# A change to a kernel

A Trainium2 kernel in raw Bass. Each change is traced through the code before it is run; then its result is given, and at the end why.

## The inputs

From the reference program:

~~~python
D_MODEL = 1024
BATCH = 1
SEQ = 256
DEPTH = 1
N_MIXERS = 4
EPS = 1e-6
CONV_WIDTH = 31
HGRN_EXPAND = 128
HGRN_HEADS = D_MODEL // HGRN_EXPAND
HGRN_CHUNK = 64
POOL_WINDOWS = (2, 4, 8, 16)
POOL_GROUPS = len(POOL_WINDOWS)
POOL_DIM = D_MODEL // POOL_GROUPS
SB_HEADS = 16
SB_HEAD_DIM = D_MODEL // SB_HEADS
SB_BLOCK = 128
MOE_GROUPS = 4
MOE_EXPERTS_PER_GROUP = 8
MOE_EXPERTS = MOE_GROUPS * MOE_EXPERTS_PER_GROUP
MOE_TOP_K = 2
MOE_HIDDEN = D_MODEL // 2
MOE_BLOCK = 128
DEPTH_2 = 2
N_A = DEPTH_2 // 2
N_B = DEPTH_2 - N_A
H_A = 16
NOPE_A = 64
ROPE_A = 32
V_A = 64
Q_LORA = 768
KV_LORA = 256
WIDTH_A = H_A * V_A
QBLOCK = 128
H_B = 16
HD_B = 64
WIDTH_B = H_B * HD_B
MOBA_BLOCK = 256
MOBA_TOPK = 3
QCHUNK = 8
THETA = 10000.0
LN_EPS = 1e-5
RMS_EPS = 1e-6
ALPHA = (2 * DEPTH_2) ** 0.25
BETA = (8 * DEPTH_2) ** (-0.25)
_drawn_inputs = setup_inputs
def setup_inputs(seed=0):
    out = dict(first_inputs(seed))
    for name, value in second_inputs(seed + 1).items():
        if name != "x":
            out[name + "_2"] = value
    return out
def setup_inputs(seed=0):
    import zlib
    import numpy as np
    out = dict(_drawn_inputs(seed))
    spreads = {}
    factors = {'ada_b': 3.007,
     'norm_mix_g': 5.403,
     'conv_b_in': 8.0,
     'conv_b_dw': 7.356,
     'conv_ln_g': 4.909,
     'conv_ln_b': 6.692,
     'moe_b_rg': 8.0,
     'moe_b_re': 8.0,
     'mla_q_norm_2': 8.0,
     'mla_kv_norm_2': 8.0}
    for name, (base, spread) in spreads.items():
        noise = np.random.default_rng([zlib.crc32(name.encode()), seed]).standard_normal(out[name].shape)
        drawn = base * np.exp(spread * noise) if base else spread * noise
        out[name] = __import__('jax').numpy.asarray(drawn.astype(out[name].dtype))
    for name, factor in factors.items():
        out[name] = (out[name] * factor).astype(out[name].dtype)
    return out
~~~

## The kernel

This version passes the check below. Parts that the changes do not touch are left out, as marked.

~~~python
from contextlib import ExitStack
import numpy as np
import concourse.bass as bass
from concourse import mybir
ALU = mybir.AluOpType
ACT = mybir.ActivationFunctionType
F32 = mybir.dt.float32
I32 = mybir.dt.int32
AX = mybir.AxisListType
P = 128
T = 256
NT = T // P
D = 1024
KD = D // P
TAPS = 31
EXPERTS = 32
GROUPS = 4
PER_GROUP = EXPERTS // GROUPS
CHOICES = GROUPS + EXPERTS
HIDDEN = 512
KF = HIDDEN // P
SLOTS_A = 2 * T
WIN = 64
PADDED = SLOTS_A + WIN
NOWHERE = SLOTS_A
BIG = 1e30
EPS = 1e-6
LN_EPS = 1e-5
ALPHA = 4 ** 0.25
HEADS = 16
NOPE, ROPE = 64, 32
QK = NOPE + ROPE
HD = 64
KQ = 768 // P
KKV = 256 // P
SCALE_A = QK ** -0.5
SCALE_B = HD ** -0.5
SLOT = 4096
RING = 9
RING_C = 7
BODY = 3
LOOPS = EXPERTS // BODY
PEELED = EXPERTS - LOOPS * BODY
PE_TAPS = 7
DIAGS = 8
SPLIT = 640
ROWS_AT = 13
GATES_AT = 13
C_IDENT, C_ONES = 0, P
R_STRICT, R_IOTA = 0, P
R_IOTA32 = R_IOTA
R_IOTA2 = P + SLOTS_A
R_COLS = 2 * P + SLOTS_A
A_MASK, A_COS, A_SIN = 0, T, 2 * T
A_COLS = 3 * T
B_COLS = 2 * T
# ... lines 57 to 59 left out
COL = {}
# ... lines 61 to 67 left out
PAR = _at + TAPS * KD
DW_ROWS = TAPS * KD // 2
def two_blocks(nc, A, out):
    with ExitStack() as ctx:
        def sb(name, shape, dt=F32):
            return ctx.enter_context(nc.sbuf_tensor(name, shape, dt))
        sems = {}
        def sem(name):
            if name not in sems:
                sems[name] = ctx.enter_context(nc.semaphore(name))
            return sems[name]
        R0 = RING * SLOT
        R = R0 + KD * T
        arena = sb("arena", [P, R + 13312])
        consts = sb("consts", [P, 2 * P])
        par = sb("par", [P, PAR])
# ... lines 84 to 87 left out
        ps = [ctx.enter_context(nc.psum_tensor(f"bank{i}", [P, 512], F32)) for i in range(8)]
        def area(off, k, n):
            return arena[:, off:off + k * n].rearrange("p (k n) -> p k n", k=k)
        ident = consts[:, C_IDENT:C_IDENT + P]
        ones = consts[:, C_ONES:C_ONES + P]
        def col(name, j=0):
            return par[:, COL[name] + j:COL[name] + j + 1]
# ... lines 95 to 102 left out
        y = area(R + 8432, KD, T)
        sg = area(R + 10480, 4, T)
        diag = area(R + 11504, DIAGS, P)
        rows = area(R + 12528, 4, P)
        cact = area(R + 13040, KD, 32)
        ada_rows = arena[:, R + 12528:R + 13040]
        std = arena[:, R + 6144:R + 6144 + T]
        scaled = x_tok.rearrange("p a b -> p (a b)").rearrange("p (k n) -> p k n", k=KD)
        h2 = area(R + 4608, KD, T)
        h2_tok = area(R + 6656, NT, D)
        small = arena[:, R + 9216:R + 10240]
        sel = area(R + 10240, NT, SLOTS_A)
        rc = arena[:, R + 12528:R + 12528 + R_COLS]
        wr = arena[:, R + 8704:R + 8704 + KD * CHOICES].rearrange("p (k n) -> p k n", k=KD)
        logit_rows = small[0:CHOICES, 640:640 + T]
        xg = area(R, KD, PADDED)
        xw = [area(R + 4608 + b * KD * WIN, KD, WIN) for b in range(BODY)]
        weighted = [area(R + 6144 + b * NT * P, NT, P) for b in range(BODY)]
        silu_g = arena[0:WIN, R + 6912:R + 6912 + HIDDEN]
        hid = arena[0:WIN, R + 7424:R + 7424 + HIDDEN]
        turned_e = [arena[:, R + 10240 + b * 512:R + 10752 + b * 512] for b in range(BODY)]
        hid_t = [a[:, 0:KF * WIN].rearrange("p (f n) -> p f n", f=KF) for a in turned_e]
        comb = [a[:, KF * WIN:512] for a in turned_e]
        y_e = arena[:, R + 11776:R + 12288]
        qh = area(RING_C * SLOT, HEADS, T)
        kh = area((RING_C + 1) * SLOT, HEADS, T)
        cq = area(R, KQ + KKV, T)
        gate = area(R + 2048, KD, T)
        v = area(R + 4096, NT, D)
        o = area(R + 6144, KD, T)
        sq2 = o
        raw = area(R + 6144, 4, 2 * T)
        prob = area(R + 8192, 4, 3 * P)
        prob_t = area(R + 9728, 4, 3 * P)
        ac = arena[:, R + 11264:R + 11264 + A_COLS]
        std2 = arena[:, R + 12032:R + 12288]
        smin = area(R + 12288, 4, 2)
        ssum = area(R + 12296, 4, 2)
# ... lines 141 to 149 left out
        def slot(s, k=KD, n=512):
            return arena[:, s * SLOT:s * SLOT + k * n].rearrange("p (k n) -> p k n", k=k)
        use, fills, reads = {}, [0] * 8, [0] * 8
        def plan(name, b, readers=1, counted=1):
            use[name] = (b, fills[b], reads[b], reads[b] + readers)
            fills[b] += counted
            reads[b] += readers
# ... lines 157 to 164 left out
            plan(("glu_g", j), 2 * (j % 2) + 1)
        for pair in range(KD // 2):
            plan(("conv", pair), 4 + pair % 2, readers=2, counted=0)
        for g in (1, 2):
            plan(("ada", g), 5 + g)
            plan(("mod", g), g - 1)
        plan("mean1", 6, readers=0)
        plan("var1", 7)
        for j in range(KD):
            plan(("proj1", j), j % 4)
        plan("ms2", 7)
        plan("logit_rows", 4)
        plan("logit", 5)
        for t in range(NT):
            for half in range(2):
                plan(("h2tok", t, half), 2 * t + half)
        plan("rank", 4, 1)
        for j in range(KD):
            plan(("gather", j), j % 4)
        BEFORE_EXPERTS = list(reads)
        for n in range(4):
            plan(("acc", n), 4 + n, readers=2, counted=0)
        plan("ms3", 7)
        for j in range(KQ + KKV):
            plan(("cq", j), j % 4)
        plan("msq", 7)
        plan("mskv", 6)
        plan("krope", 4)
        for j in range(KD // 2):
            plan(("gate", 0, j), j % 4)
        for t in range(NT):
            for n in range(2):
                plan(("v1", t, n), 2 * t + n)
        for g in range(HEADS // 4):
            plan(("kn", g), g % 4, readers=2)
        for g in range(HEADS // 4):
            plan(("qn", g), g % 2, readers=2)
            plan(("qr", g), 2 + g % 2)
        for layer in (0, 1):
# ... lines 204 to 211 left out
            for i in range(HEADS + 3):
                if i < HEADS:
                    plan(("s", layer, i), i % 2)
                if 0 <= i - 2 < HEADS:
                    plan(("pt", layer, i - 2), 2 + i % 2)
                if 0 <= i - 3 and (i - 3) % 2 == 0:
                    plan(("o", layer, (i - 3) // 2), 4 + (i - 3) // 2 % 2)
            for t in range(NT):
# ... lines 220 to 229 left out
        def may_fill(pe, name):
            b, _, before, _ = use[name]
            if before:
                pe.wait_ge(sem(f"bank{b}_read"), before)
            return ps[b]
        def filled(eng, name):
            b, n, _, _ = use[name]
            eng.wait_ge(sem(f"bank{b}_full"), n + 1)
            return ps[b]
        def full(name):
            return sem(f"bank{use[name][0]}_full")
        def read(name):
            return sem(f"bank{use[name][0]}_read")
        def moved(eng, name):
            b, _, _, after = use[name]
            eng.wait_ge(sem(f"bank{b}_read"), after)
        def partly_moved(eng, name, n):
            b, _, before, _ = use[name]
            eng.wait_ge(sem(f"bank{b}_read"), before + n)
        def cols(w, lo, n, k=KD):
            return w[:, lo:lo + n].rearrange("(k p) n -> p k n", p=P)
        chunks = []
        def chunk(name, s, parts, last):
            chunks.append((name, s, parts, last))
# ... lines 254 to 257 left out
        for i, (kind, n) in enumerate(order):
# ... lines 259 to 261 left out
            elif kind == "glu":
                w = arena[:, s * SLOT:(s + 1) * SLOT].rearrange("p (k n) -> p k n", k=KD)
                chunk((kind, n), s, [(w[:, :, 0:256], cols(win, 256 * n, 256)),
                                     (w[:, :, 256:512], cols(win, D + 256 * n, 256))], ("glu_g", 2 * n + 1))
            else:
                chunk((kind, n), s, [(slot(s), cols(A["conv_w_out"][0], 512 * n, 512))], ("proj1", 4 * n + 3))
        CHUNKS_A = len(chunks)
        assert CHUNKS_A % RING == 0
        def next_c():
            return (RING_C - 1 + len(chunks) - CHUNKS_A) % RING_C
# ... lines 272 to 299 left out
        for i, (name, s, parts, _) in enumerate(chunks):
            if i == CHUNKS_A:
                EXPERT_BASE = list(count)
# ... lines 303 to 307 left out
        def arrived(eng, name):
            eng.wait_ge(sem(f"slot{place[name]}"), landed[name])
            return place[name]
        gu_full, silu_done, hid_ready = sem("gate_up_full"), sem("silu_done"), sem("hidden_ready")
        t_full, t_moved = sem("turned_full"), sem("turned_moved")
        y_full, y_moved, win_ready = sem("down_full"), sem("down_moved"), sem("window_ready")
        GU_BANK, Y_BANK, T_BANK = ps[0], ps[1], ps[2]
        ACC = ps[4:8]
        C_T = BODY
        expert_w = [A["moe_w_gate"][0], A["moe_w_up"][0], A["moe_w_down"][0]]
        def overflow(eng):
            eng.wait_ge(sem("table_ready"), 1)
            most = eng.value_load(table[0:1, EXPERTS:EXPERTS + 1], min_val=0, max_val=T)
            return most > WIN
        S_P1, S_P2, S_W1, S_W2 = 1000, 1002, 1004, 1006
        block = ctx.enter_context(nc.Block())
# ... lines 324 to 326 left out
            def load(i):
                _, s, parts, _ = chunks[i]
                for dst, src in parts:
                    sp.dma_start(dst, src).then_inc(sem(f"slot{s}"), 16)
# ... lines 331 to 336 left out
            def load_matrix(e, b, m):
                s = 3 * b + m
                dst = slot(s) if m < 2 else slot(s, KF, D)
                src = expert_w[m][bass.ds(e, 1)].rearrange("e (k p) n -> p (e k) n", p=P)
                sp.dma_start(dst, src).then_inc(sem(f"slot{s}"), 16)
# ... lines 342 to 391 left out
        def _(pool):
# ... lines 393 to 400 left out
                                       ALU.mult, ALU.add).then_inc(sem("diag_ready"), 1)
                    made += 1
            pool.wait_ge(sem("diag_used"), made)
            pool.memset(y_e, 0.0).then_inc(sem("zeros_ready"), 1)
            pool.wait_ge(sem("h2_ready"), KD)
            pool.memset(xg[:, :, SLOTS_A:PADDED], 0.0).then_inc(sem("pad_ready"), 1)
            pool.wait_ge(sem("pad_ready"), 1)
            pool.wait_ge(sem("table_ready"), 1)
            def window(e, r, b, ready):
                place = e if r == 0 else e + (4 + EXPERTS * r)
                ranks = small[:, P * r:P * (r + 1)].rearrange("p (q e) -> p q e", q=2 * NT)
                pool.tensor_copy(own[:, b, :].unsqueeze(2), ranks[:, :, bass.ds(e, 1)]).then_inc(sem("own_ready"), 1)
                pool.wait_ge(sem("own_ready"), e + 1 if r == 0 else e * 3 + (EXPERTS + r))
                at = pool.value_load(table[0:1, bass.ds(place, 1)], min_val=0, max_val=SLOTS_A)
                for t in range(NT):
                    pool.tensor_scalar(weighted[b][:, t, :], rc[:, R_IOTA2:R_IOTA2 + P], own[:, b, t:t + 1],
                                             own[:, b, NT + t:NT + t + 1], ALU.is_equal, ALU.mult)
                if b == 0 and r == 0:
                    for j in range(KD - 4, KD):
                        moved(pool, ("gather", j))
                pool.tensor_copy(xw[b], xg[:, :, bass.ds(at, WIN)]).then_inc(ready, 1)
            with pool.Fori(0, LOOPS) as it:
                for b in range(BODY):
                    pool.wait_ge(t_full, it * BODY + (b + 1))
                    window(it * BODY + b, 0, b, win_ready)
            for b in range(PEELED):
                pool.wait_ge(t_full, LOOPS * BODY + b + 1)
                window(LOOPS * BODY + b, 0, b, win_ready)
            pool.sem_inc(sem("over_done"), 1)
            with pool.If(overflow(pool)):
                pool.wait_ge(sem("combined"), 1)
                with pool.Fori(0, EXPERTS) as e:
                    for r in range(1, 4):
                        pool.wait_ge(sem("over_done"), e * 3 + r)
                        window(e, r, 0, sem("over_window"))
            pool.wait_ge(sem("krope_ready"), 1)
            src = raw[NOPE:QK, 3, 0:T].unsqueeze(1).broadcast_to((ROPE, HEADS, T))
# ... lines 438 to 443 left out
            def scale_probs(n):
                pool.wait_ge(sem("sum_inverse"), n + 1)
                b = n % 4
                pool.tensor_scalar(prob[:, b, 0:P], prob[:, b, 0:P], srec[:, b, 0:1], 0.0, ALU.mult, ALU.add)
                pool.tensor_scalar(prob[:, b, P:3 * P], prob[:, b, P:3 * P], srec[:, b, 1:2], 0.0,
                                   ALU.mult, ALU.add).then_inc(sem("probs_ready"), 1)
# ... lines 450 to 480 left out
        def _(act):
            def rows_of(name):
                a = A[name]
                n = len(a.shape)
                flat = a if n == 1 else a.rearrange("a b -> (a b)")
                return flat.rearrange("(r n) -> r n", n=P)
# ... lines 487 to 498 left out
            def norm_std(name, n, eps):
                bank = filled(act, name)
                to = std if name in ("ms1", "var1", "ms2") else std2
                act.activation(to, bank[:, 0:T], ACT.Sqrt, bias=eps, scale=1.0 / n).then_inc(read(name), 1)
# ... lines 503 to 515 left out
            def sigmoid(j):
                bank = filled(act, ("glu_g", j))
                if j >= 4:
                    moved(act, ("glu_a", j - 4))
                act.activation(sg[:, j % 4, :], bank[:, 0:T], ACT.Sigmoid, bias=col("conv_b_in", KD + j)) \
                    .then_inc(read(("glu_g", j)), 1)
            def convolved(pair):
                act.wait_ge(sem("conv_done"), 2 * pair + 2)
                bank = ps[use[("conv", pair)][0]]
                for c in range(2):
                    j = 2 * pair + c
                    act.activation(y[:, j, :], bank[:, c * T:(c + 1) * T], ACT.Identity, bias=col("conv_b_dw", j)) \
                        .then_inc(read(("conv", pair)), 1)
# ... lines 529 to 552 left out
                    act.dma_start(wr[:, :, GROUPS:CHOICES], cols(A["moe_w_re"][0], 0, EXPERTS)) \
                        .then_inc(sem("router_in"), 16)
            norm_std("ms2", D, eps6)
            for j in range(KD):
                act.wait_ge(sem("h2_scaled"), j + 1)
                act.activation(h2[:, j, :], scaled[:, j, :], ACT.Identity, bias=mod[:, 24 + j:25 + j]) \
                    .then_inc(sem("h2_ready"), 1)
            for t in range(NT):
                for half in range(2):
                    name = ("h2tok", t, half)
                    bank = filled(act, name)
                    act.activation(h2_tok[:, t, half * 512:(half + 1) * 512], bank[:, :], ACT.Copy) \
                        .then_inc(read(name), 1)
            act.wait_ge(sem("group_shifted"), 1)
            act.activation(small[:, 80:88], small[:, 80:88], ACT.Exp).then_inc(sem("group_exp"), 1)
            act.wait_ge(sem("pair_shifted"), 1)
            act.activation(small[:, 88:90], small[:, 88:90], ACT.Exp).then_inc(sem("pair_exp"), 1)
            for j in range(0, KD, 2):
                bank = filled(act, ("gather", j))
                act.activation(xg[:, j, 0:SLOTS_A], bank[:, :], ACT.Copy).then_inc(read(("gather", j)), 1)
            def silu(full_sem, n, done):
                act.wait_ge(full_sem, n)
                act.activation(silu_g, GU_BANK[WIN:2 * WIN, :], ACT.Silu).then_inc(done, 1)
            def move_turned(full_sem, n, b, done):
                act.wait_ge(full_sem, n)
                act.activation(turned_e[b], T_BANK[:, :], ACT.Copy).then_inc(done, 1)
            silu(gu_full, 1, silu_done)
            with act.Fori(0, LOOPS) as it:
                for b in range(BODY):
                    move_turned(t_full, it * BODY + (C_T + b + 1), b, t_moved)
                    silu(gu_full, it * BODY + (b + 2), silu_done)
            for e in range(LOOPS * BODY + 1, EXPERTS + 1):
                move_turned(t_full, C_T + e, (e - 1) % BODY, t_moved)
                if e < EXPERTS:
                    silu(gu_full, e + 1, silu_done)
            more = overflow(act)
            act.wait_ge(sem("combined"), 1)
            with act.If(more):
                with act.Fori(0, 3 * EXPERTS) as n:
                    silu(sem("over_gate_up"), n + 1, sem("over_silu"))
                    move_turned(sem("over_turned"), n + 1, 0, sem("over_turned_moved"))
                act.wait_ge(sem("over_done"), 3 * EXPERTS + 1)
            for j in range(KD):
                moved(act, ("acc", j // 2))
                act.activation(sq2[:, j, :], xT[:, j, :], ACT.Square).then_inc(sem("squared3"), 1)
# ... lines 598 to 606 left out
            bank = filled(act, "krope")
            act.activation(raw[NOPE:QK, 3, 0:T], bank[NOPE:QK, 0:T], ACT.Copy).then_inc(read("krope"), 1)
            for j in range(KD // 2):
                name = ("gate", 0, j)
                bank = filled(act, name)
                act.activation(gate[:, j, :], bank[:, 0:T], ACT.Silu).then_inc(read(name), 1)
            for t in range(NT):
                name = ("v1", t, 0)
                bank = filled(act, name)
                act.activation(v[:, t, 0:512], bank[:, :], ACT.Copy).then_inc(read(name), 1)
            for g in range(HEADS // 4):
                name = ("kn", g)
                bank = filled(act, name)
                act.activation(kh[0:NOPE, 4 * g:4 * g + 4:2, :], bank[0:NOPE, :].rearrange("p (h n) -> p h n", h=2),
                               ACT.Copy).then_inc(read(name), 1)
            for g in range(HEADS // 4):
                name = ("qn", g)
                bank = filled(act, name)
                act.activation(qh[0:NOPE, 4 * g:4 * g + 4:2, :], bank[0:NOPE, :].rearrange("p (h n) -> p h n", h=2),
                               ACT.Copy).then_inc(read(name), 1)
                name = ("qr", g)
                bank = filled(act, name)
                if g >= 2:
                    act.wait_ge(sem("q_ready"), g - 1)
                act.activation(raw[:, g % 2, 0:T], bank[:, 0:T], ACT.Copy).then_inc(read(name), 1)
            def attention(layer):
                for i in range(HEADS + 2):
# ... lines 634 to 646 left out
                    if i >= 2:
# ... lines 648 to 650 left out
                        if n >= 4:
                            filled(act, ("o", layer, (n - 4) // 2))
                        act.activation(prob_t[:, n % 4, :], bank[:, 0:3 * P], ACT.Copy).then_inc(read(name), 1)
            def out_norm(layer):
                for t in range(NT):
                    act.wait_ge(sem("moments_ready"), NT * layer + t + 1)
                    act.activation(stats[:, t, 14:15], stats[:, t, 13:14], ACT.Sqrt, bias=eps5) \
                        .then_inc(sem("row_deviation"), 1)
            def turned_back(t):
                name = ("back", t, 0)
                bank = filled(act, name)
                for j in range(KD // 2):
                    act.activation(xT[:, j, t * P:(t + 1) * P], bank[:, j * P:(j + 1) * P], ACT.Identity,
                                   bias=col("ln_b_2", j), scale=col("ln_g_2", j)).then_inc(read(name), 1)
# ... lines 665 to 669 left out
            for n in range(2):
                for j in range(KD):
                    name = ("raw", n, j)
                    bank = filled(act, name)
                    if n:
                        act.wait_ge(sem("turned"), j + 1)
                    act.activation(raw_b[:, j, :], bank[:, 0:T], ACT.Copy).then_inc(read(name), 1)
                for w in range(4):
                    name = ("gate", 1, w) if n else ("v2", w // 2, w % 2)
# ... lines 679 to 681 left out
                    else:
                        act.activation(v[:, w // 2, (w % 2) * 512:(w % 2 + 1) * 512], bank[:, :], ACT.Copy) \
                            .then_inc(read(name), 1)
            attention(1)
            out_norm(1)
        @block.tensor
        def _(pe):
# ... lines 689 to 702 left out
            def total(name, src, tiles, ready):
                bank = may_fill(pe, name)
                for k in range(tiles):
                    ready(k)
                    mm = pe.matmul(bank[:, 0:T], ones, src[:, k, :], start=(k == 0), stop=(k == tiles - 1))
                mm.then_inc(full(name), 1)
            def project(name, w, lo, m, rhs, k0=0, n=T, at=0, part=0, tiles=KD, done=True, ready=None):
                bank = ps[use[name][0]]
                for k in range(tiles):
                    if ready:
                        ready(k)
                    mm = pe.matmul(bank[part:part + m, at:at + n], w[:, k, lo:lo + m], rhs[:, k0 + k, :],
                                   start=(k == 0), stop=(k == tiles - 1))
                if done:
                    mm.then_inc(full(name), 1)
            total("ms1", sq, KD, lambda k: pe.wait_ge(sem("squared0"), k + 1))
            def ada(g):
                pe.wait_ge(sem("c_ready"), 1)
                bank = may_fill(pe, ("ada", g))
                for i in range(4):
                    w = slot(arrived(pe, ("ada", 4 * g + i)))
                    for k in range(KD):
                        for c in range(4):
                            mm = pe.matmul(bank[32 * c:32 * c + 32, i * P:(i + 1) * P], cact[:, k, :],
                                           w[:, k, c * P:(c + 1) * P], start=(k == 0), stop=(k == KD - 1),
                                           skip_group_check=True)
                mm.then_inc(full(("ada", g)), 1)
            def ada_columns(g):
                bank = may_fill(pe, ("mod", g))
                moved(pe, ("ada", g))
                for i in range(4):
                    mm = pe.transpose(bank[:, i * P:(i + 1) * P], ada_rows[:, i * P:(i + 1) * P], ident)
                mm.then_inc(full(("mod", g)), 1)
            ada(0)
            ada_columns(0)
            def glu(j):
                w = slot(arrived(pe, ("glu", j // 2)))
                may_fill(pe, ("glu_a", j))
                project(("glu_a", j), w, (j % 2) * P, P, h,
                        ready=(lambda k: pe.wait_ge(sem("h_ready"), k + 1)) if j == 0 else None)
                may_fill(pe, ("glu_g", j))
                project(("glu_g", j), w, 256 + (j % 2) * P, P, h)
            def convolve(j):
                bank = may_fill(pe, ("conv", j // 2))
                pe.wait_ge(sem("u_edge"), 1)
                moved(pe, ("glu_a", j))
                for w in range(PE_TAPS):
                    made = j * PE_TAPS + w
                    pe.wait_ge(sem("diag_ready"), made + 1)
                    mm = pe.matmul(bank[:, (j % 2) * T:(j % 2 + 1) * T], diag[:, made % DIAGS, :],
                                   u[:, j, w:w + T], start=(w == 0), stop=(w == PE_TAPS - 1))
                    mm.then_inc(sem("diag_used"), 1)
# ... lines 755 to 781 left out
            def token_major(t, half):
                name = ("h2tok", t, half)
                bank = may_fill(pe, name)
                for j in range(4):
                    mm = pe.transpose(bank[:, j * P:(j + 1) * P], h2[:, 4 * half + j, t * P:(t + 1) * P], ident)
                mm.then_inc(full(name), 1)
# ... lines 788 to 797 left out
            def open_sums(n):
                pe.wait_ge(sem(f"bank{4 + n}_read"), BEFORE_EXPERTS[4 + n])
                pe.matmul(ACC[n][:, :], ones[0:1, :], y_e[0:1, :], start=True, stop=False, skip_group_check=True)
            pe.wait_ge(sem("zeros_ready"), 1)
            for n in (2, 3, 1):
                open_sums(n)
            pe.wait_ge(sem("chosen"), 1)
            pe.wait_ge(sem("route_in"), 16)
            bank = may_fill(pe, "rank")
            strict = rc[:, R_STRICT:R_STRICT + P]
            picked = small[:, 384:448].rearrange("p (t e) -> p t e", t=NT)
            pe.matmul(bank[:, 0:32], strict, picked[:, 0, :], start=True, stop=True)
            pe.matmul(bank[:, 32:64], ones, picked[:, 0, :], start=True, stop=False)
            pe.matmul(bank[:, 32:64], strict, picked[:, 1, :], start=False, stop=True)
            pe.matmul(bank[:, 64:96], ones, picked[:, 0, :], start=True, stop=False)
            pe.matmul(bank[:, 64:96], ones, picked[:, 1, :], start=False, stop=True).then_inc(full("rank"), 1)
            open_sums(0)
            for j in range(KD):
                name = ("gather", j)
                bank = may_fill(pe, name)
                for t in range(NT):
                    pe.wait_ge(sem("sel_ready"), t + 1)
                    moved(pe, ("h2tok", t, j // 4))
                    mm = pe.matmul(bank[:, :], h2_tok[:, t, j * P:(j + 1) * P], sel[:, t, :],
                                   start=(t == 0), stop=(t == NT - 1))
                mm.then_inc(full(name), 1)
            for b in range(4):
                if BEFORE_EXPERTS[b]:
                    pe.wait_ge(sem(f"bank{b}_read"), BEFORE_EXPERTS[b])
            def gate_up(b, wu, wg):
                for k in range(KD):
                    for half, w in ((0, wu), (1, wg)):
                        mm = pe.matmul(GU_BANK[half * WIN:(half + 1) * WIN, :], xw[b][:, k, :], w[:, k, :],
                                       start=(k == 0), stop=(k == KD - 1), skip_group_check=True)
                return mm
            def turn(b):
                for t in range(NT):
                    lo = KF * WIN + t * P
                    pe.transpose(T_BANK[:, lo:lo + P], weighted[b][:, t, :], ident)
                for f in range(KF):
                    mm = pe.transpose(T_BANK[:, f * WIN:(f + 1) * WIN], hid[:, f * P:(f + 1) * P],
                                      ident[0:WIN, 0:WIN])
                return mm
            def down(b, w):
                for f in range(KF):
                    for half in range(2):
                        mm = pe.matmul(Y_BANK[half * WIN:(half + 1) * WIN, :], hid_t[b][:, f, :],
                                       w[:, f, half * 512:(half + 1) * 512], start=(f == 0), stop=(f == KF - 1),
                                       skip_group_check=True)
                return mm
            def combine(b):
                for j in range(4):
                    for half in range(2):
                        rows_ = slice(half * WIN, (half + 1) * WIN)
                        mm = pe.matmul(ACC[2 * half + j // 2][:, (j % 2) * T:(j % 2 + 1) * T],
                                       y_e[rows_, j * P:(j + 1) * P], comb[b][rows_, :],
                                       start=False, stop=False, skip_group_check=True)
                return mm
            def begin(e, b, uses, first=False):
                pe.wait_ge(win_ready, e + 1)
                pe.wait_ge(sem(f"slot{3 * b}"), uses(3 * b, 0))
                pe.wait_ge(sem(f"slot{3 * b + 1}"), uses(3 * b + 1, 0))
                if not first:
                    pe.wait_ge(hid_ready, e)
                gate_up(b, slot(3 * b + 1), slot(3 * b)).then_inc(gu_full, 1)
            def finish(e, b, uses, second=False):
                b1, b2 = (b - 1) % BODY, (b - 2) % BODY
                pe.wait_ge(hid_ready, e)
                turn(b1).then_inc(t_full, 1)
                if not second:
                    pe.wait_ge(y_moved, e - 1)
                    combine(b2)
                pe.wait_ge(sem(f"slot{3 * b1 + 2}"), uses(3 * b1 + 2, -1 if b == 0 else 0))
                pe.wait_ge(t_moved, e)
                down(b1, slot(3 * b1 + 2, KF, D)).then_inc(y_full, 1)
            def last_uses(s, back):
                return (LOOPS + 1 + back) * 16 + EXPERT_BASE[s]
            for e in range(BODY):
                begin(e, e, lambda s, back: EXPERT_BASE[s] + 16, first=e == 0)
                if e:
                    finish(e, e, lambda s, back: EXPERT_BASE[s] + 16, second=e == 1)
            with pe.Fori(1, LOOPS) as it:
                for b in range(BODY):
                    for part in (begin, finish):
                        part(it * BODY + b, b, lambda s, back: it * 16 + (EXPERT_BASE[s] + 16 + 16 * back))
            for b in range(PEELED):
                e = LOOPS * BODY + b
                finish(e, b, last_uses)
                begin(e, b, last_uses)
            more = overflow(pe)
            finish(EXPERTS, EXPERTS % BODY, last_uses)
            pe.wait_ge(y_moved, EXPERTS)
            combine((EXPERTS - 1) % BODY).then_inc(sem("combined"), 1)
            with pe.If(more):
                with pe.Fori(0, EXPERTS) as e:
                    pe.wait_ge(sem("over_in"), e * 48 + 48)
                    for r in range(3):
# ... lines 895 to 934 left out
            def pairs(name, w, heads, lo, rhs, k0, tiles):
                bank = may_fill(pe, name)
                for c in range(2):
                    for k in range(tiles):
                        for half in range(2):
                            mm = pe.matmul(bank[half * NOPE:(half + 1) * NOPE, c * T:(c + 1) * T],
                                           w[:, k, heads + 2 * c + half, lo:lo + NOPE], rhs[:, k0 + k, :],
                                           start=(k == 0), stop=(k == tiles - 1), skip_group_check=True)
                mm.then_inc(full(name), 1)
# ... lines 944 to 955 left out
            def more_gates(layer, w, i):
                tile = i // 3
                name = ("gates", layer, tile // 2)
                bank = may_fill(pe, name) if i % 6 == 0 else ps[use[name][0]]
                for k in range(3 * (i % 3), min(3 * (i % 3) + 3, KD)):
                    mm = pe.matmul(bank[:, (tile % 2) * T:(tile % 2 + 1) * T], w[:, k, tile * P:(tile + 1) * P],
                                   xT[:, k, :], start=(k == 0), stop=(k == KD - 1), skip_group_check=True)
                if i % 6 == 5:
                    mm.then_inc(full(name), 1)
            def attention(layer, q_of, k_of, ready, w):
                for i in range(HEADS + 3):
# ... lines 967 to 984 left out
                    if i >= 3:
# ... lines 986 to 994 left out
                        if n % 2:
                            mm.then_inc(full(name), 1)
                    if layer == 0 and 0 <= i - ROWS_AT < 2 * NT:
                        t, half = divmod(i - ROWS_AT, 2)
                        name = ("rows", t, half)
# ... lines 1000 to 1003 left out
            def out_layer(layer):
                ws = [slot(arrived(pe, ("wo", layer, half))) for half in range(2)]
                for t in range(NT):
                    for half in range(2):
# ... lines 1008 to 1014 left out
                        mm.then_inc(full(name), 1)
                        if layer == 0 and t == 1:
                            turn_back(half)
            def turn_back(t):
                pe.wait_ge(sem("row_normed"), t + 1)
                for half in range(2):
                    name = ("back", t, half)
                    bank = may_fill(pe, name)
                    for j in range(4):
                        mm = pe.transpose(bank[:, j * P:(j + 1) * P],
                                          x_rows[:, t, (4 * half + j) * P:(4 * half + j + 1) * P], ident)
                    mm.then_inc(full(name), 1)
            def ready_a(i):
                if i == 0:
                    pe.wait_ge(sem("krope_spread"), 1)
                    for g in range(HEADS // 4):
                        moved(pe, ("kn", g))
                    pe.wait_ge(sem("mla_in"), 16)
                    for t in range(NT):
                        for n in range(2):
                            moved(pe, ("v1", t, n))
                moved(pe, ("qn", i // 4))
                pe.wait_ge(sem("q_ready"), i // 4 + 1)
# ... lines 1038 to 1040 left out
            def layer_ready(k):
                for t in range(NT):
                    partly_moved(pe, ("back", t, k // 4), k % 4 + 1)
# ... lines 1044 to 1065 left out
            def ready_b(i):
                if i == 0:
                    for t in range(NT):
                        for n in range(2):
                            moved(pe, ("v2", t, n))
                pe.wait_ge(sem("turned"), KD + i // 2 + 1)
# ... lines 1072 to 1076 left out
        def _(dve):
            steps = [0]
            def then(ins):
                steps[0] += 1
                ins.then_inc(sem("vector_step"), 1)
                dve.wait_ge(sem("vector_step"), steps[0])
            rstd_count = [0]
            def inverse(name, parked):
                moved(dve, name)
                dve.reciprocal(parked, std if name in ("ms1", "var1", "ms2") else std2) \
                    .then_inc(sem("rstd_ready"), 1)
                rstd_count[0] += 1
                dve.wait_ge(sem("rstd_ready"), rstd_count[0])
                return parked
            def rstd_of(name):
                return inverse(name, ps[use[name][0]][:, T:2 * T])
# ... lines 1093 to 1102 left out
            def ada_row(g):
                bank = filled(dve, ("ada", g))
                dve.tensor_copy(ada_rows, bank[:, :]).then_inc(read(("ada", g)), 1)
            def modulation(g):
                bank = filled(dve, ("mod", g))
                dve.tensor_tensor(mod[:, 16 * g:16 * g + 16].rearrange("p (i c) -> p i c", i=4),
                                  bank[:, :].rearrange("p (i c n) -> p i c n", i=4, c=4)[:, :, :, 0],
                                  par[:, 16 * g:16 * g + 16].rearrange("p (i c) -> p i c", i=4),
                                  ALU.add).then_inc(read(("mod", g)), 1)
                moved(dve, ("mod", g))
# ... lines 1113 to 1121 left out
            def merge_glu(j):
                bank = filled(dve, ("glu_a", j))
                moved(dve, ("glu_g", j))
                dve.scalar_tensor_tensor(out=u[:, j, TAPS - 1:], in0=bank[:, 0:T], scalar=col("conv_b_in", j),
                                         in1=sg[:, j % 4, :], op0=ALU.add, op1=ALU.mult) \
                    .then_inc(read(("glu_a", j)), 1)
# ... lines 1128 to 1182 left out
            def tmp(at, n, e):
                return small[:, at:at + n * e].rearrange("p (t e) -> p t e", t=n)
            def wide(a, n):
                return a.unsqueeze(2).broadcast_to((P, NT, n))
# ... lines 1187 to 1253 left out
            dve.wait_ge(sem("slots_known"), 1)
            iota = rc[:, R_IOTA:R_IOTA + SLOTS_A]
            for t in range(NT):
                then(dve.tensor_scalar(sel[:, t, :], iota, small[:, S_P1 + t:S_P1 + t + 1], None, ALU.is_equal))
                dve.scalar_tensor_tensor(out=sel[:, t, :], in0=iota, scalar=small[:, S_P2 + t:S_P2 + t + 1],
                                         in1=sel[:, t, :], op0=ALU.is_equal, op1=ALU.add) \
                    .then_inc(sem("sel_ready"), 1)
            for t in range(NT):
# ... lines 1262 to 1265 left out
            then(dve.scalar_tensor_tensor(out=pos.rearrange("p t e -> p (t e)"),
                                          in0=pos.rearrange("p t e -> p (t e)"), scalar=1.0,
                                          in1=picked.rearrange("p t e -> p (t e)"), op0=ALU.add, op1=ALU.mult))
            for r in range(4):
                if r < 3:
                    then(dve.tensor_copy(small[:, P * r + 64:P * r + 128], small[:, 448:512]))
                then(dve.tensor_scalar(small[:, P * r:P * r + 64], pos.rearrange("p t e -> p (t e)"),
                                       -1.0 - WIN * r, None, ALU.add))
            row = tmp(740, 1, 132)[0:1, 0, :]
            then(dve.tensor_copy(row[:, 0:EXPERTS], start[0:1, :]))
            then(dve.memset(row[:, EXPERTS:EXPERTS + 4], 0.0))
            then(dve.tensor_reduce(row[:, EXPERTS:EXPERTS + 1], cnt[0:1, :], AX.X, ALU.max))
            for r in range(1, 4):
                lo = EXPERTS + 4 + EXPERTS * (r - 1)
                then(dve.tensor_scalar(row[:, lo:lo + EXPERTS], start[0:1, :], float(WIN * r), float(NOWHERE),
                                       ALU.add, ALU.min))
            dve.tensor_copy(table[0:1, :], row).then_inc(sem("table_ready"), 1)
            for j in range(1, KD, 2):
                bank = filled(dve, ("gather", j))
                dve.tensor_copy(xg[:, j, 0:SLOTS_A], bank[:, :]).then_inc(read(("gather", j)), 1)
            def gated(done):
                dve.tensor_tensor(hid, GU_BANK[0:WIN, :], silu_g, ALU.mult).then_inc(done, 1)
            def move_result(done):
                dve.tensor_copy(y_e, Y_BANK[:, :]).then_inc(done, 1)
            dve.wait_ge(silu_done, 1)
            gated(hid_ready)
            with dve.Fori(1, EXPERTS) as e:
                dve.wait_ge(silu_done, e + 1)
                dve.wait_ge(t_full, e + C_T)
                gated(hid_ready)
                dve.wait_ge(y_full, e)
                move_result(y_moved)
            more = overflow(dve)
            dve.wait_ge(y_full, EXPERTS)
            move_result(y_moved)
            dve.wait_ge(sem("combined"), 1)
            with dve.If(more):
                with dve.Fori(0, 3 * EXPERTS) as n:
                    dve.wait_ge(sem("over_silu"), n + 1)
                    gated(sem("over_hidden"))
                    dve.wait_ge(sem("over_down"), n + 1)
                    move_result(sem("over_down_moved"))
                dve.wait_ge(sem("over_done"), 3 * EXPERTS + 1)
            for j in range(KD):
# ... lines 1310 to 1367 left out
            def attention(layer, scale):
                for i in range(HEADS + 4):
# ... lines 1370 to 1382 left out
                    if 1 <= i <= HEADS:
                        b = (i - 1) % 4
                        dve.wait_ge(sem("exp_done"), 2 * (HEADS * layer + i))
                        dve.reciprocal(srec[:, b, :], ssum[:, b, :]).then_inc(sem("sum_inverse"), 1)
                    if i >= 5 and (i - 5) % 2 == 0 and (i - 5) // 2 < HEADS // 2:
                        merge(layer, (i - 5) // 2)
                    if layer == 0 and 0 <= i - ROWS_AT - 1 < 2 * NT:
                        t, half = divmod(i - ROWS_AT - 1, 2)
                        bank = filled(dve, ("rows", t, half))
                        dve.tensor_copy(x_rows[:, t, half * 512:(half + 1) * 512], bank[:, :]) \
                            .then_inc(read(("rows", t, half)), 1)
            def merge(layer, p):
                name = ("o", layer, p)
                bank = filled(dve, name)
                moved(dve, ("gate", layer, p) if p < 4 else ("gates", layer, (p - 4) // 2))
                dve.tensor_tensor(o[:, p, :], bank[:, 0:T], gate[:, p, :], ALU.mult).then_inc(read(name), 1)
# ... lines 1399 to 1458 left out
_USED = ["x", "c", "ada_w", "ada_b", "norm_mix_g", "norm_ffn_g", "final_g", "conv_w_in", "conv_b_in",
# ... lines 1460 to 1463 left out
def shape_constants():
    base = np.concatenate([np.eye(P), np.ones((P, P))], 1)
    i = np.arange(P)
    route = np.concatenate([i[:, None] < i[None, :],
                            np.broadcast_to(np.arange(SLOTS_A), (P, SLOTS_A)),
                            np.broadcast_to(np.arange(P) % WIN, (P, P))], 1)
    mask = np.concatenate([np.zeros((P, P)), np.where(i[None, :] <= i[:, None], 0.0, -BIG)], 1)
    def tables(dim):
        inv = np.float32(10000.0) ** (-np.arange(0, dim, 2, dtype=np.float32) / np.float32(dim))
        ang = np.arange(T, dtype=np.float32)[None, :] * inv.astype(np.float32)[:, None]
        ang = np.concatenate([ang, ang], 0)
        return np.cos(ang), np.sin(ang)
# ... lines 1476 to 1479 left out
    mla[:, A_COS:A_COS + T] = np.tile(cos, (P // ROPE, 1))
    mla[:, A_SIN:A_SIN + T] = np.tile(sin * sign, (P // ROPE, 1))
    cos, sin = tables(HD)
    away = np.where(np.arange(HD) < HD // 2, 1.0, -1.0)[:, None]
    moba = np.concatenate([np.tile(cos, (2, 1)), np.tile(sin * away, (2, 1))], 1)
    return {"k_base": base, "k_route": route, "k_mla": mla, "k_moba": moba}
def kernel(**inputs):
# ... lines 1487 to 1493 left out
    for name, a in given.items():
        arrays[f"in_{name}"] = a
        A[name] = nc.dram_tensor(f"in_{name}", a.shape, mybir.dt.from_np(a.dtype), kind="ExternalInput").ap()
    out = nc.dram_tensor("out_0", (1, T, D), F32, kind="ExternalOutput").ap()
# ... lines 1498 to 1501 left out
~~~

## The check

Each version is built for the chip and then run in the instruction-level simulator with its race detector on. The run must end, and the outputs must be finite and agree with the reference within bounds. A version can fail by a data race, a semaphore race, a deadlock, NaN or inf, wrong values, a read of memory that it has not written, or a refusal by the build. The simulator fills memory that was never written with NaN and refuses most reads of bytes that still belong to an earlier tile.

## Change 1, to the kernel above

~~~diff
--- before.py
+++ after.py
@@ -117,9 +117,9 @@
         logit_rows = small[0:CHOICES, 640:640 + T]
         xg = area(R, KD, PADDED)
         xw = [area(R + 4608 + b * KD * WIN, KD, WIN) for b in range(BODY)]
-        weighted = [area(R + 6144 + b * NT * P, NT, P) for b in range(BODY)]
-        silu_g = arena[0:WIN, R + 6912:R + 6912 + HIDDEN]
-        hid = arena[0:WIN, R + 7424:R + 7424 + HIDDEN]
+        weighted = [area(R + 12288 + b * NT * P, NT, P) for b in range(BODY)]
+        silu_g = arena[0:WIN, R + 8704:R + 8704 + HIDDEN]
+        hid = arena[0:WIN, R + 6144:R + 6144 + HIDDEN]
         turned_e = [arena[:, R + 10240 + b * 512:R + 10752 + b * 512] for b in range(BODY)]
         hid_t = [a[:, 0:KF * WIN].rearrange("p (f n) -> p f n", f=KF) for a in turned_e]
         comb = [a[:, KF * WIN:512] for a in turned_e]
@@ -179,8 +179,9 @@
             for half in range(2):
                 plan(("h2tok", t, half), 2 * t + half)
         plan("rank", 4, 1)
-        for j in range(KD):
-            plan(("gather", j), j % 4)
+        for half in range(2):
+            for j in range(KD):
+                plan(("gather", half, j), 1 + (j - 4) % 3 if half and j >= 4 else j % 4)
         BEFORE_EXPERTS = list(reads)
         for n in range(4):
             plan(("acc", n), 4 + n, readers=2, counted=0)
@@ -415,9 +416,9 @@
                 for t in range(NT):
                     pool.tensor_scalar(weighted[b][:, t, :], rc[:, R_IOTA2:R_IOTA2 + P], own[:, b, t:t + 1],
                                              own[:, b, NT + t:NT + t + 1], ALU.is_equal, ALU.mult)
-                if b == 0 and r == 0:
-                    for j in range(KD - 4, KD):
-                        moved(pool, ("gather", j))
+                if b < 2 and r == 0:
+                    for j in range(KD):
+                        moved(pool, ("gather", b, j))
                 pool.tensor_copy(xw[b], xg[:, :, bass.ds(at, WIN)]).then_inc(ready, 1)
             with pool.Fori(0, LOOPS) as it:
                 for b in range(BODY):
@@ -567,9 +568,14 @@
             act.activation(small[:, 80:88], small[:, 80:88], ACT.Exp).then_inc(sem("group_exp"), 1)
             act.wait_ge(sem("pair_shifted"), 1)
             act.activation(small[:, 88:90], small[:, 88:90], ACT.Exp).then_inc(sem("pair_exp"), 1)
+            def gathered(half, j):
+                name = ("gather", half, j)
+                bank = filled(act, name)
+                act.activation(xg[:, j, half * T:(half + 1) * T], bank[:, 0:T], ACT.Copy).then_inc(read(name), 1)
             for j in range(0, KD, 2):
-                bank = filled(act, ("gather", j))
-                act.activation(xg[:, j, 0:SLOTS_A], bank[:, :], ACT.Copy).then_inc(read(("gather", j)), 1)
+                gathered(0, j)
+            gathered(1, 0)
+            gathered(1, 2)
             def silu(full_sem, n, done):
                 act.wait_ge(full_sem, n)
                 act.activation(silu_g, GU_BANK[WIN:2 * WIN, :], ACT.Silu).then_inc(done, 1)
@@ -577,6 +583,8 @@
                 act.wait_ge(full_sem, n)
                 act.activation(turned_e[b], T_BANK[:, :], ACT.Copy).then_inc(done, 1)
             silu(gu_full, 1, silu_done)
+            gathered(1, 4)
+            gathered(1, 6)
             with act.Fori(0, LOOPS) as it:
                 for b in range(BODY):
                     move_turned(t_full, it * BODY + (C_T + b + 1), b, t_moved)
@@ -812,18 +820,20 @@
             pe.matmul(bank[:, 64:96], ones, picked[:, 0, :], start=True, stop=False)
             pe.matmul(bank[:, 64:96], ones, picked[:, 1, :], start=False, stop=True).then_inc(full("rank"), 1)
             open_sums(0)
-            for j in range(KD):
-                name = ("gather", j)
+            def gather(half, j):
+                name = ("gather", half, j)
                 bank = may_fill(pe, name)
                 for t in range(NT):
                     pe.wait_ge(sem("sel_ready"), t + 1)
                     moved(pe, ("h2tok", t, j // 4))
-                    mm = pe.matmul(bank[:, :], h2_tok[:, t, j * P:(j + 1) * P], sel[:, t, :],
+                    mm = pe.matmul(bank[:, 0:T], h2_tok[:, t, j * P:(j + 1) * P], sel[:, t, half * T:(half + 1) * T],
                                    start=(t == 0), stop=(t == NT - 1))
                 mm.then_inc(full(name), 1)
-            for b in range(4):
-                if BEFORE_EXPERTS[b]:
-                    pe.wait_ge(sem(f"bank{b}_read"), BEFORE_EXPERTS[b])
+            for j in range(KD):
+                gather(0, j)
+            for j in range(4):
+                gather(1, j)
+            pe.wait_ge(sem("bank0_read"), BEFORE_EXPERTS[0])
             def gate_up(b, wu, wg):
                 for k in range(KD):
                     for half, w in ((0, wu), (1, wg)):
@@ -874,6 +884,11 @@
                 return (LOOPS + 1 + back) * 16 + EXPERT_BASE[s]
             for e in range(BODY):
                 begin(e, e, lambda s, back: EXPERT_BASE[s] + 16, first=e == 0)
+                if e == 0:
+                    for j in range(4, KD):
+                        gather(1, j)
+                    for b in range(1, 4):
+                        pe.wait_ge(sem(f"bank{b}_read"), BEFORE_EXPERTS[b])
                 if e:
                     finish(e, e, lambda s, back: EXPERT_BASE[s] + 16, second=e == 1)
             with pe.Fori(1, LOOPS) as it:
@@ -1280,15 +1295,22 @@
                 then(dve.tensor_scalar(row[:, lo:lo + EXPERTS], start[0:1, :], float(WIN * r), float(NOWHERE),
                                        ALU.add, ALU.min))
             dve.tensor_copy(table[0:1, :], row).then_inc(sem("table_ready"), 1)
+            def gathered(half, j):
+                name = ("gather", half, j)
+                bank = filled(dve, name)
+                dve.tensor_copy(xg[:, j, half * T:(half + 1) * T], bank[:, 0:T]).then_inc(read(name), 1)
             for j in range(1, KD, 2):
-                bank = filled(dve, ("gather", j))
-                dve.tensor_copy(xg[:, j, 0:SLOTS_A], bank[:, :]).then_inc(read(("gather", j)), 1)
+                gathered(0, j)
+            gathered(1, 1)
+            gathered(1, 3)
             def gated(done):
                 dve.tensor_tensor(hid, GU_BANK[0:WIN, :], silu_g, ALU.mult).then_inc(done, 1)
             def move_result(done):
                 dve.tensor_copy(y_e, Y_BANK[:, :]).then_inc(done, 1)
             dve.wait_ge(silu_done, 1)
             gated(hid_ready)
+            gathered(1, 5)
+            gathered(1, 7)
             with dve.Fori(1, EXPERTS) as e:
                 dve.wait_ge(silu_done, e + 1)
                 dve.wait_ge(t_full, e + C_T)
~~~

### Trace

1. Hunks in order.
   - Hunk 1 moves `weighted` to R+12288..13056, `silu_g` to R+8704..9216 and `hid` to R+6144..6656.
   - Hunk 2 splits each gather into two 256-column halves. Banks are j%4, but half 1 with j>=4 uses 1+(j-4)%3.
   - Hunk 3: Pool waits for all eight of half b in windows b=0 and b=1.
   - Hunk 4: ACT moves (0,even), (1,0), (1,2).
   - Hunk 5: after the first `silu`, ACT moves (1,4), (1,6).
   - Hunk 6: PE gathers (0,0..7) and (1,0..3), then waits for bank 0 only.
   - Hunk 7: after `begin(0)`, PE gathers (1,4..7) and waits for banks 1 to 3.
   - Hunk 8: DVE moves (0,odd), (1,1), (1,3), and after the first `gated` (1,5), (1,7).

2. Why the buffers move. `h2_tok = area(R + 6656, NT, D)` spans 6656..8704. The old `silu_g` (6912..7424) and `hid` (7424..7936) lay inside it, and it is now read after the first `silu`. The new `hid` ends at 6656, the new `silu_g` starts at 8704, and `xw` covers 4608..6144. None of the expert buffers touches `h2_tok` any more.

3. Does `hid` at 6144..6656 destroy live data? `h2` spans 4608..6656, so columns j=6,7 lie beneath it. Their printed PE readers are the `h2tok` transposes, queued before every gather. DVE writes `hid` only after `dve.wait_ge(silu_done, 1)`, which follows `gate_up(0)`. The Trainium skill's TensorE page says matmuls complete in program order, so the transposes are over. `std` at 6144..6400 belongs to the earlier `ms2` stage. After the experts, `sq2` at 6144 is written behind `moved(act, ("acc", j // 2))`, which comes after the last turn.

4. `silu_g` at 8704..9216 covers `wr` (8704..8992). The router products lie on the PE ahead of `rank`, since `chosen` depends on them, and `silu` waits for `gu_full`. `small` starts at 9216, so the end meets it exactly. `prob` (8192..9728) is an attention buffer and comes later.

5. Does `weighted` at 12288..13056 overwrite `rc`? `rc` starts at 12528: strict 12528..12656, iota 12656..13168, iota2 13168..13296. `weighted[0]` is 12288..12544 and clips strict; `weighted[1]` is 12544..12800 and `weighted[2]` is 12800..13056, both in strict or iota. Iota2, which Pool reads for every window, begins at 13168 and is untouched.
   Strict is read by the rank matmuls. Iota is read by the `sel` instructions on DVE. Pool starts its windows behind `pool.wait_ge(sem("table_ready"), 1)`, incremented by a DVE copy that is queued after both `sel` writes and whose inputs derive from rank. DVE is a strict FIFO with a pipe flush per operation, so these reads precede. The suspicion closes there.

6. Other tenants of that range: `diag` 11504..12528 is closed by `pool.wait_ge(sem("diag_used"), made)`. `ada_rows` and `cact` (to 13296) already lie under the `rc` load. `y_e` ends at 12288. `smin` and `ssum` at 12288..12304 are attention buffers, written after `combined`. Lines 141 to 149 are left out and cannot be checked.

7. `sel` lasts longer now. It occupies 10240..11264, under `turned_e[0]` and `turned_e[1]`. The late gathers (1,4..7) read `sel[:, t, 256:512]`. The first overwrite is `move_turned(t_full, C_T + 1, 0, ...)`, needing `t_full` 4. `C_T` is 3, and Pool's first window needs 1 before any turn, so the initial three increments come from lines left out. `turn(0)` is in `finish(1)`, behind the late gathers in PE order. The overwrite is ordered.

8. Bank sequences in plan order:
   - bank 0: (0,0), (0,4), (1,0);
   - bank 1: (0,1), (0,5), (1,1), (1,4), (1,7);
   - bank 2: (0,2), (0,6), (1,2), (1,5);
   - bank 3: (0,3), (0,7), (1,3), (1,6).

   PE fills in that same order, so the `plan` counts match. Bank 1 is read by DVE three times, then ACT, then DVE. Can increments from two engines meet the wrong wait? (1,4) is filled only after DVE's read of (1,1), by `may_fill`, and (1,7) only after ACT's read of (1,4). Each reader also waits for its own full count, so the increments are serial.

9. PSUM use against the experts. `begin(0)` writes only `GU_BANK = ps[0]`, behind `bank0_read` at `BEFORE_EXPERTS[0]`; the last bank 0 gather is (1,0), so nothing remains to be read. Bank 1 (`Y_BANK`) and bank 2 (`T_BANK`) are first used in `finish(1)`, after the waits for banks 1 to 3. Dropping `if BEFORE_EXPERTS[b]` is harmless, as every count is nonzero. Each gather opens with `start=(t == 0)` in a bank with no other open group; the open accumulators are in banks 4 to 7.

10. Deadlock walk. PE finishes (0,0..7) and (1,0..3) with ACT and DVE moving them. Pool's window 0 needs half 0 only, so `win_ready` becomes 1 and `begin(0)` runs. `gu_full` 1 frees ACT's `silu`, then DVE's `gated`. PE fills (1,4) in bank 1, (1,5) in bank 2, (1,6) in bank 3; its fill of (1,7) needs ACT's read of (1,4), and ACT waits only for `gate_up(0)`, already issued. DVE takes (1,5), (1,7). PE passes its three waits, and `begin(1)` waits for window 1, which needs half 1 complete. Window 2 needs `t_full` 3, the initial value. No cycle forms.

11. Does window 0 read columns not yet written? Pool does `xg[:, :, bass.ds(at, WIN)]` after only half 0 (columns 0..255). `at` is `table[0,0]`, copied from `start[0:1, :]`. Its computation is left out, but `start` takes the role of the first slot of each expert, and for expert 0 a running start is 0. The read is then columns 0..63, disjoint from the half 1 writes at 256..511. Window 1 may begin at up to 256 if expert 0 is full, and it waits for all of half 1. Window 2 follows on the same Pool queue. In later trips, for example it=5 b=0, and in the two peeled windows, the waits are already met. Overflow windows with r>=1 wait for `combined`.

12. `xw[0]` at 4608..5120 overwrites `h2` columns 0,1. It is written after `moved(pool, ("gather", 0, j))` for all j, and those gathers follow the transposes on PE. `xw[1]` and `xw[2]` follow on the Pool queue.

13. Operand rules and content. `bank[:, 0:T]` and `sel[:, t, half*T:(half+1)*T]` are both 256 fp32 columns, 1 KiB, within one bank. ACT and DVE may read PSUM. `hid` and `silu_g` start at partition 0 as before, so DVE keeps one start quadrant. All 16 (half, j) pairs are moved: ACT eight, DVE eight. Every printed use of the old ("gather", j) name has been converted.

14. Weighing. No fault was found. The riskiest access is Pool's window 0 read of `xg` while half 1 is still being written; the eight `moved(pool, ("gather", b, j))` waits with a start of 0 close it. Next is `weighted` over strict and iota, closed by the `table_ready` wait. The remaining doubt is the left-out layout and the left-out `start` computation. The forecast is a pass.

Verdict before the run: it passes the check (chance of passing: 88 in 100).

### Result

The version passed the check. It also gave the right result on a Trainium2 chip.

## Why change 1 passed

A near version failed with a data race:

~~~text
RaceCondition: Single-core race (core 0)
WRITE(arena) without proper synchronization with prior op READ(arena) which is PE instruction #774, but this WRITE is only synchronized with PE instructions through #773.
Prior Instruction I-2511 :  PE Matmult wait:S[bank1_read]>=10 out=[dt.float32@bank1_set:[[512, 128], [1, 256]]] in=[dt.float32@arena_set+49408:[[52224, 128], [1, 256]], dt.float32@arena_set+46080:[[52224, 128], [1, 128]]] start_tensor_calc=True stop_tensor_calc=False tile_size=(128, 128) tile_position=(0, 0) 
[cut]
~~~

From that version to this one:

~~~diff
--- before.py
+++ after.py
@@ -118,7 +118,7 @@
         xg = area(R, KD, PADDED)
         xw = [area(R + 4608 + b * KD * WIN, KD, WIN) for b in range(BODY)]
-        weighted = [area(R + 6144 + b * NT * P, NT, P) for b in range(BODY)]
-        silu_g = arena[0:WIN, R + 6912:R + 6912 + HIDDEN]
-        hid = arena[0:WIN, R + 7424:R + 7424 + HIDDEN]
+        weighted = [area(R + 12288 + b * NT * P, NT, P) for b in range(BODY)]
+        silu_g = arena[0:WIN, R + 8704:R + 8704 + HIDDEN]
+        hid = arena[0:WIN, R + 6144:R + 6144 + HIDDEN]
         turned_e = [arena[:, R + 10240 + b * 512:R + 10752 + b * 512] for b in range(BODY)]
         hid_t = [a[:, 0:KF * WIN].rearrange("p (f n) -> p f n", f=KF) for a in turned_e]
~~~

The late gathers are the weak spot. After `begin(0)` the PE still runs `gather(1, j)` for j = 4 to 7, reading `h2_tok`, R+6656 to R+8704. In the code, `silu(gu_full, 1, silu_done)` waits only for the first `gate_up`, so nothing orders its write after those reads. The version is safe because `silu_g` now starts at R+8704, `hid` is R+6144 to R+6656 and `weighted` starts at R+12288: all lie outside `h2_tok`.

The near version kept `silu_g` at R+6912 to R+7424. With R = 38912, the message's read at 46080 is R+7168, the `h2_tok` operand of j = 4, t = 0, and 49408 is R+10496, `sel` half 1. So I-2511, PE #774, is the first matmul of `gather(1, 4)`, and #773 is likely the last matmul of `gate_up`, which increments `gu_full`. The message cuts the writer. Likely it is the `silu_g` write: it covers R+7168, whereas old `hid` began at R+7424 and old `weighted` ended at R+6912.

Before the change `silu_g` and `hid` were safe in the same places: every gather preceded `gate_up` on the PE, and waits for the four banks' reads stood between. That a write must be ordered after an earlier engine's read of the same bytes comes from the message. The pass and the correct chip result agree with disjoint ranges.

The trace in hindsight. Step 2 decided it: `h2_tok` "is now read after the first `silu`", and the old `silu_g` and `hid` lay inside it. It leaves out that old `weighted[2]`, R+6656 to R+6912, lay inside too. Step 14 ranks window 0's `xg` read as riskiest, while the near run shows the `h2_tok` overlap that step 2 had already closed. Step 11 rested on `start`, whose computation is left out, and steps 6 and 7 on left-out lines for the layout and the first three `t_full` increments; the pass supports them for the tested inputs only. Other routings were not run.

To carry over. When matmuls are moved past the point where another engine is released by an earlier semaphore, list every scratch range that engine then writes and check each against the operands those matmuls still read.
